# A change to a kernel

A Trainium2 kernel in Tile. Each change is traced through the code before it is run; then its result is given, and at the end why.

## The inputs

From the reference program:

~~~python
D_MODEL = 1024
BATCH = 1
SEQ = 1024
DEPTH = 1
A_HEADS = D_MODEL // 128
A_HEAD_DIM = 64
A_WIDTH = A_HEADS * A_HEAD_DIM
A_PATTERNS = ((128, 1), (512, 4), (2048, 16))
BLK = 128
NEG = -1e30
B_HEADS = D_MODEL // 256
B_EXPAND = 128
B_HEAD_V = 128
B_WIDTH_K = B_HEADS * B_EXPAND
B_WIDTH = B_HEADS * B_HEAD_V
B_CHUNK = 64
FFN_HIDDEN = ((8 * D_MODEL // 3 + 255) // 256) * 256
PLE_DIM = 256
EPS = 1e-6
IN_SIZES = (A_WIDTH, A_WIDTH, A_WIDTH,
            B_WIDTH_K, B_WIDTH_K, B_WIDTH, B_WIDTH,
            D_MODEL, D_MODEL)
IN_TOTAL = sum(IN_SIZES)
IN_SPLITS = [int(s) for s in np.cumsum(IN_SIZES)[:-1]]
kernel_name = "hybrid_dilated_attn_hgrn2_gated_merge"
_first_inputs = setup_inputs
_narrow_inputs = setup_inputs
_drawn_inputs = setup_inputs
def setup_inputs(seed: int = 0) -> dict:
    key = jax.random.key(seed)
    ks = jax.random.split(key, 20)
    nrm = lambda k, shape, fan_in: jax.random.normal(k, shape, jnp.float32) * (fan_in ** -0.5)
    gain = lambda k, shape: 1.0 + 0.01 * jax.random.normal(k, shape, jnp.float32)
    return {
        "x": jax.random.normal(ks[0], (BATCH, SEQ, D_MODEL), jnp.float32),
        "p": jax.random.normal(ks[1], (DEPTH, BATCH, SEQ, PLE_DIM), jnp.float32),
        "norm_mix": gain(ks[2], (DEPTH, D_MODEL)),
        "w_in": nrm(ks[3], (DEPTH, D_MODEL, IN_TOTAL), D_MODEL),
        "hg_lb": 0.1 * jax.random.normal(ks[4], (DEPTH + 1, B_WIDTH_K), jnp.float32),
        "hg_norm": gain(ks[5], (DEPTH, B_HEAD_V)),
        "w_a_up": nrm(ks[6], (DEPTH, A_WIDTH, D_MODEL), A_WIDTH),
        "w_b_up": nrm(ks[7], (DEPTH, B_WIDTH, D_MODEL), B_WIDTH),
        "w_out": nrm(ks[8], (DEPTH, D_MODEL, D_MODEL), D_MODEL),
        "norm_ffn": gain(ks[9], (DEPTH, D_MODEL)),
        "w_gu": nrm(ks[10], (DEPTH, D_MODEL, 2 * FFN_HIDDEN), D_MODEL),
        "w_down": nrm(ks[11], (DEPTH, FFN_HIDDEN, D_MODEL), FFN_HIDDEN),
        "norm_ple": gain(ks[12], (DEPTH, D_MODEL)),
        "w_pe": nrm(ks[13], (DEPTH, PLE_DIM, D_MODEL), PLE_DIM),
        "w_pg": nrm(ks[14], (DEPTH, D_MODEL, D_MODEL), D_MODEL),
        "norm_final": gain(ks[15], (D_MODEL,)),
    }
def setup_inputs(seed=0):
    import zlib
    import numpy as np
    out = dict(_first_inputs(seed))
    spreads = {}
    factors = {}
    for name, (base, spread) in spreads.items():
        noise = np.random.default_rng([zlib.crc32(name.encode()), seed]).standard_normal(out[name].shape)
        drawn = base * np.exp(spread * noise) if base else spread * noise
        out[name] = __import__('jax').numpy.asarray(drawn.astype(out[name].dtype))
    for name, factor in factors.items():
        out[name] = (out[name] * factor).astype(out[name].dtype)
    return out
def setup_inputs(seed=0):
    out = dict(_narrow_inputs(seed))
    wider = {'norm_mix': 8.82, 'hg_norm': 12.0, 'norm_ffn': 9.75, 'norm_ple': 12.0, 'norm_final': 6.44}
    for name, times in wider.items():
        mean = out[name].mean()
        out[name] = (mean + times * (out[name] - mean)).astype(out[name].dtype)
    return out
def setup_inputs(seed=0):
    import zlib
    import numpy as np
    out = dict(_drawn_inputs(seed))
    spreads = {}
    factors = {'norm_ple': 3.035}
    for name, (base, spread) in spreads.items():
        noise = np.random.default_rng([zlib.crc32(name.encode()), seed]).standard_normal(out[name].shape)
        drawn = base * np.exp(spread * noise) if base else spread * noise
        out[name] = __import__('jax').numpy.asarray(drawn.astype(out[name].dtype))
    for name, factor in factors.items():
        out[name] = (out[name] * factor).astype(out[name].dtype)
    return out
~~~

## The kernel

This version passes the check below. Parts that the changes do not touch are left out, as marked.

~~~python
import math
from collections import deque
from contextlib import ExitStack
from itertools import chain, islice
import numpy as np
import concourse.bass as bass
import concourse.tile as tile
from concourse import mybir
from concourse._compat import with_exitstack
F32 = mybir.dt.float32
F32R = mybir.dt.float32r
U8 = mybir.dt.uint8
AF = mybir.ActivationFunctionType
ALU = mybir.AluOpType
PSUM = bass.MemoryType.PSUM
DRAM = bass.MemoryType.DRAM
P = 128
S = 1024
D = 1024
KD = D // P
NTOK = S // P
AW = 512
NPAIR = 4
HB = 4
FH = 2816
NF = FH // P
ORDER = (1, 5, 7, 2, 3, 4, 6)
DOWN_ORDER = (1, 5, 2, 6, 3, 7, 4)
NH = NF // 2
PARTS = ((0, 4), (4, 4), (8, 3))
WARM = 12
NSTART, NTOGETHER = 4, 3
LEAD, EVERY = (1, 1), (1, 2)
Y_ROW, Y_PV, Y_START = (0.4, 0.9), (0.6, 0.8), 0.5
SCALE_A, SCALE_B = 0.9, (1.6, 1.3, 1.3, 1.3, 1.0)
EPS = 1e-6
LEVELS = (1, 2, 4, 8, 16, 32, 64)
V_MIX, V_FFN, V_PLE, V_FIN, V_LB0, V_LB1, V_HGN = 0, 8, 16, 24, 32, 36, 40
NVEC = 41
class Ring:
    count = 0
    def __init__(self, pool, tags):
        self.pool, self.tags, self.n = pool, list(tags), 0
    def next(self, shape, dtype, name):
        tag = self.tags[self.n % len(self.tags)]
        self.n += 1
        Ring.count += 1
        return self.pool.tile(list(shape), dtype, tag=tag, name=f"{name}_{Ring.count}")
class Then:
    def __init__(self, first, n, rest):
        self.rings = [first] * n + [rest]
    def next(self, *args):
        return (self.rings.pop(0) if len(self.rings) > 1 else self.rings[0]).next(*args)
class Filler:
    def __init__(self):
        self.queue, self.credit = deque(), 0.0
    def add(self, gen):
        self.queue.append(gen)
        return gen
    def step(self):
        gen = self.queue[0]
        try:
            return next(gen)
        except StopIteration:
            self.queue.popleft()
            return 0.0
    def run(self, us):
        self.credit += us
        while self.queue and self.credit > 0:
            self.credit -= self.step()
        if not self.queue:
            self.credit = 0.0
    def finish(self, gen=None):
        while self.queue if gen is None else gen in self.queue:
            self.step()
    def along(self, steps, scale):
        for us in steps:
            self.run(us * scale)
def drain(gen):
    for _ in gen:
        pass
def beside(steps, prep):
    for us in steps:
        next(prep, None)
        yield us
    drain(prep)
@with_exitstack
def block_kernel(ctx: ExitStack, tc: tile.TileContext, a: dict, out: bass.AP):
    nc = tc.nc
    pe, dve, act, pool = nc.tensor, nc.vector, nc.scalar, nc.gpsimd
    cp = ctx.enter_context(tc.tile_pool(name="cp", bufs=1))
    sm = ctx.enter_context(tc.tile_pool(name="sm", bufs=8))
    sb = ctx.enter_context(tc.tile_pool(name="sb", bufs=1))
    ps = ctx.enter_context(tc.tile_pool(name="ps", bufs=1, space=PSUM))
    dr = ctx.enter_context(tc.tile_pool(name="dr", bufs=1, space=DRAM))
    def ring(ids):
        return Ring(sb, [f"s{i}" for i in ids])
    def half_ring(ids):
        return Ring(sb, [f"h{i}" for i in ids])
    def pring(*tags):
        return Ring(ps, tags)
    ident = cp.tile([P, P], F32, name="ident")
    ones = cp.tile([P, P], F32, name="ones")
    lmask = cp.tile([P, len(LEVELS), P // 2], U8, name="lmask")
    vec = cp.tile([P, NVEC], F32, name="vec")
    eps = cp.tile([P, 1], F32, name="eps")
    ones_r = cp.tile([P, P], F32R, name="ones_r")
    dve.memset(ones, 1.0)
    act.copy(ones_r, ones)
    dve.memset(eps, EPS)
    def f32(t):
        return t.bitcast(F32)
    RAW, HI, LO = ring(range(0, 3)), ring(range(3, 6)), ring([8, 6, 7])
    def weight(src, shape, hi_ring=None, lo_ring=None):
        raw = RAW.next(shape, F32, "wr")
        nc.sync.dma_start(raw, src)
        hi = (hi_ring or HI).next(shape, F32R, "wh")
        lo = (lo_ring or LO).next(shape, F32R, "wl")
        pool.tensor_scalar(hi, raw, 1.0, 0.0, ALU.mult, ALU.add)
        dve.tensor_sub(lo, raw, f32(hi))
        return hi, lo
    def weight_parts(src, shape):
        raw, hi, lo = RAW.next(shape, F32, "wr"), HI.next(shape, F32R, "wh"), LO.next(shape, F32R, "wl")
        def part(j):
            ks = slice(4 * j, 4 * j + 4)
            nc.sync.dma_start(raw[:, ks], src[:, ks])
            pool.tensor_scalar(hi[:, ks], raw[:, ks], 1.0, 0.0, ALU.mult, ALU.add)
            dve.tensor_sub(lo[:, ks], raw[:, ks], f32(hi)[:, ks])
        return (hi, lo), part
    def gemm_steps(dst, w, x, c0, n, ks, first=True, last=True):
        hi, lo = w
        for k in ks:
            xh, xl = x[k]
            pe.matmul(dst, hi[:, k, :], xh[:, c0 : c0 + n], start=first and k == ks[0], stop=False)
            pe.matmul(dst, hi[:, k, :], xl[:, c0 : c0 + n], start=False, stop=False)
            pe.matmul(dst, lo[:, k, :], xh[:, c0 : c0 + n], start=False, stop=last and k == ks[-1])
            yield 3 * 0.214 * n / 512
    def gemm(*args, **kw):
        drain(gemm_steps(*args, **kw))
    def newton(y, acc, tmp):
        dve.tensor_mul(tmp, y, y)
        dve.scalar_tensor_tensor(tmp, tmp, -0.5, acc, op0=ALU.mult, op1=ALU.mult)
        return dve.scalar_tensor_tensor(y, tmp, 1.5, y, op0=ALU.add, op1=ALU.mult)
    def rstd_rep(dst, sq, bank, inv, t1, t2, first=True):
        pe.matmul(bank, ones, sq, start=first, stop=True)
        act.activation(dst, bank, AF.Abs_reciprocal_sqrt, bias=eps, scale=inv)
        read = act.activation(t1, bank, AF.Identity, bias=eps, scale=inv)
        return read, newton(dst, t1, t2)
    def split(src, hr, lr):
        h, l = hr.next([P, S], F32R, "h"), lr.next([P, S], F32R, "l")
        act.copy(h, src)
        dve.tensor_sub(l, src, f32(h))
        return h, l
    def split_gain(src, gcol, hi, lo):
        act.activation(hi, src, AF.Identity, scale=vec[:, gcol : gcol + 1])
        dve.scalar_tensor_tensor(lo, src, vec[:, gcol : gcol + 1], f32(hi), op0=ALU.mult, op1=ALU.subtract)
    halves = c0, c1 = slice(0, 512), slice(512, 1024)
    def block(slots, src, eng=dve):
        t = slots.next([P, 2, 512], F32R, "B")
        act.copy(t[:, 0], src)
        eng.tensor_sub(t[:, 1], src, f32(t)[:, 0])
        return t[:, 0], t[:, 1]
    def right_b11(f, i, n, slots):
        return block(slots, f[i][:, c0])
    def right_t1(f, i, n, slots, eng=dve):
        dve.tensor_sub(f[i][:, c0], f[i][:, c1], f[i][:, c0])
        return block(slots, f[i][:, c0], eng)
    def right_t3(f, i, n, slots, eng=dve):
        pool.tensor_sub(f[i][:, c1], f[i + n][:, c1], f[i][:, c1])
        return block(slots, f[i][:, c1], eng)
    def right_b21(f, i, n, slots):
        return block(slots, f[i + n][:, c0])
    def right_b22(f, i, n, slots):
        return block(slots, f[i + n][:, c1])
    def right_t4(f, i, n, slots, t2=None, eng=dve):
        if t2 is None:
            t2 = f[i + n][:, c1]
            pool.tensor_sub(t2, t2, f[i][:, c0])
        dve.tensor_sub(f[i + n][:, c0], f[i + n][:, c0], t2)
        return block(slots, f[i + n][:, c0], eng)
    def right_t2(f, i, n, slots, t2=None, eng=dve):
        return block(slots, f[i + n][:, c1] if t2 is None else t2, eng)
    RIGHT = {1: right_b11, 5: right_t1, 7: right_t3, 2: right_b21, 3: right_b22, 4: right_t4, 6: right_t2}
    def product_part(dst, q, right, more, first, last):
        for k, (bh, bl) in enumerate(right):
            end = last and k == len(right) - 1
            pe.matmul(dst, q[:, 0, k], bh, start=first and not more and k == 0, stop=False, skip_group_check=more)
            pe.matmul(dst, q[:, 0, k], bl, start=False, stop=False, skip_group_check=more)
            pe.matmul(dst, q[:, 1, k], bh, start=False, stop=end, skip_group_check=more)
    def winograd(units, qr, sr, after=()):
        def lefts():
            for src0, src1, n in units:
                w0, w1 = RAW.next([P, 2 * n, P], F32, "w0"), RAW.next([P, 2 * n, P], F32, "w1")
                nc.sync.dma_start(w0, src0)
                nc.sync.dma_start(w1, src1)
                a11, a12, a21, a22 = w0[:, :n], w0[:, n:], w1[:, :n], w1[:, n:]
                s12, s34 = sr.next([P, 2, n, P], F32, "s12"), sr.next([P, 2, n, P], F32, "s34")
                s1, s2, s3, s4 = s12[:, 0], s12[:, 1], s34[:, 0], s34[:, 1]
                pool.tensor_add(s1, a21, a22)
                pool.tensor_sub(s3, a11, a21)
                pool.tensor_sub(s2, s1, a11)
                pool.tensor_sub(s4, a12, s2)
                left = {1: a11, 2: a12, 3: s4, 4: a22, 5: s1, 6: s2, 7: s3}
                for m in ORDER:
                    q = qr.next([P, 2, n, P], F32R, "q")
                    act.copy(q[:, 0], left[m])
                    dve.tensor_sub(q[:, 1], left[m], f32(q)[:, 0])
                    yield q
        left_gen, ahead, unit_gen = chain(lefts(), after), [], iter(enumerate(units))
        banks = (pring("b0", "b1", "b2", "ov"), pring("pt0", "pt1", "sp"))
        def lead():
            ahead.extend(islice(left_gen, len(qr.tags) - len(ahead)))
        def next_left():
            lead()
            return ahead.pop(0)
        def product(dst, n, right, more):
            product_part(dst, next_left(), right[:n], more, True, True)
        def unit(right, tr):
            i, (_, _, n) = next(unit_gen)
            if i % 2 == 0:
                b1, b2, b3, b4 = (banks[0].next([P, 512], F32, "u") for _ in range(4))
            else:
                b1, b2 = (banks[1].next([P, 512], F32, "u") for _ in range(2))
                b34 = banks[1].next([P, 2, 512], F32, "u")
                b3, b4 = b34[:, 0], b34[:, 1]
            m, v = tr.next([P, 2, 512], F32, "m"), tr.next([P, 2, 512], F32, "v")
            bank = {1: b1, 2: b1, 3: b4, 4: b3, 5: b4, 6: b2, 7: b3}
            kept = {1: m[:, 0], 5: m[:, 1]}
            m57, u = v[:, 0], v[:, 1]
            for j in ORDER:
                product(bank[j], n, right[j], j in (2, 3, 4))
                if j in kept:
                    act.copy(kept[j], bank[j])
                if j == 7:
                    dve.tensor_add(m57, b3, kept[5])
                if j == 6:
                    dve.tensor_add(u, b2, kept[1])
                yield j, {2: b1, 3: b4, 4: b3, 7: m57, 6: u}.get(j)
        return unit, next_left, lead
    H = ring(range(9, 25))
    SQ = ring([47])
    MS = pring("pt0")
    TMP = ring([37, 38])
    EV = half_ring([0, 1, 2])
    sg_dram = dr.tile([16, P, S], F32, name="sg_dram")
    def gate_row(j):
        return (j % 2) * 8 + j // 2
    XR, SQT = ring(range(25, 33)), ring([39, 40])
# ... lines 249 to 251 left out
    scratch = cp.tile([P, 1], F32, name="scratch")
    act.activation(scratch, eps, AF.Square)
    warm = MS.next([P, 512], F32, "warm")
    for _ in range(WARM):
        pe.matmul(warm[:, :P], ones, ones, start=True, stop=True)
    w_start = [weight_parts(a["w_in"][20 + t], [P, KD, P]) for t in range(NTOGETHER)]
    both = ps.tile([P, 2, 512], F32, tag="sp", name="start")
    banks = [ps.tile([P, 512], F32, tag=t, name=f"start_{t}") for t in ("b0", "b1", "b2", "ov")]
    banks = [banks[:2], banks[2:], [both[:, 0], both[:, 1]]]
    TB = {5: (33, 34, 35, 36), 7: (41, 42, 43, 44), 4: (25, 26, 27, 45), 6: (32, 29, 30, 48)}
    right = {j: [None] * 4 for j in TB}
    def start_rights(j, i):
        for k in {5: (i,), 7: (i + 4,)}.get(j, ()):
            act.activation(xr8[k], xr8[k], AF.Identity, scale=vec[:, V_MIX + k : V_MIX + k + 1])
        right[j][i] = RIGHT[j](xr8, i, 4, ring([TB[j][i]]))
    def latest(engine):
        return next(i for i in reversed(nc.cur_bb.bb.instructions) if i.engine == engine)
    for k in range(KD):
        xr = XR.next([P, S], F32, "xr")
        h, l = H.next([P, S], F32R, "xh"), H.next([P, S], F32R, "xl")
        for c, cs in enumerate(halves if k == 0 else [slice(0, S)]):
            nc.sync.dma_start(xr[:, cs], a["xT"][k][:, cs])
            if k == 0:
# ... lines 275 to 292 left out
        for ((hi, lo), _), bs in zip(w_start, banks):
            for b, cs in zip(bs, halves):
                pe.matmul(b, hi[:, k, :], h[:, cs], start=k == 0, stop=False)
                pe.matmul(b, hi[:, k, :], l[:, cs], start=False, stop=False)
                pe.matmul(b, lo[:, k, :], h[:, cs], start=False, stop=k == KD - 1)
        if k == 6:
            nc.sync.dma_start(ident, a["ident"])
# ... lines 300 to 302 left out
    rs = ring([46]).next([P, S], F32, "rs")
    t1, t2 = TMP.next([P, S], F32, "t"), TMP.next([P, S], F32, "t")
    for c in range(2):
        cs = slice(c * 512, c * 512 + 512)
        scale_read, _ = rstd_rep(rs[:, cs], sqs[:, cs], MS.next([P, 512], F32, "ms"), 1.0 / D, t1[:, cs], t2[:, cs])
    with tc.issue_after(last_sum.ins):
        w_next = weight(a["w_in"][20 + NTOGETHER], [P, KD, P], ring([45]), ring([48]))
# ... lines 310 to 313 left out
    banks.append([ps.tile([P, 512], F32, tag=t, name=f"start_{t}") for t in ("pt1", "pt0")])
    for b, cs in zip(banks[-1], halves):
        gemm(b, w_next, xg, cs.start, 512, range(KD))
    GT = ring([37, 38, 39])
    for t, bs in enumerate(banks):
        ev = GT.next([P, S], F32, "gt")
        for c, cs in enumerate(halves):
            emptied = dve.tensor_mul(ev[:, cs], bs[c], rs[:, cs])
            first_emptied = emptied if t < 2 else first_emptied
        nc.sync.dma_start(sg_dram[gate_row(t)], ev)
    MM = pring("b0", "b1", "b2", "sp", "ov")
    QK, VR, PT = ring(range(25, 34)), ring([39, 37, 38, 40, 36, 2, 5, 7]), ring([45, 48])
    PR = (ring([34, 35]), ring(range(41, 45)))
    OT = half_ring([3])
    ya_dram = dr.tile([NPAIR, P, S], F32, name="ya_dram")
    yb_dram = dr.tile([HB, P, S], F32, name="yb_dram")
    qk_dram = dr.tile([2 * NPAIR, P, S], F32, name="qk_dram")
    hg_dram = {n: dr.tile([HB, P, S], F32, name=f"hg{n}_dram") for n in "fkqg"}
    def proj_chunk(dst, w, c):
        cs = slice(c * 512, c * 512 + 512)
        b = MM.next([P, 512], F32, "mm")
        yield from gemm_steps(b, w, xg, c * 512, 512, range(KD))
        dve.tensor_mul(dst, b, rs[:, cs])
    def qk_parts(p, h, res):
# ... lines 338 to 341 left out
        for cs in halves:
            raw = EV.next([P, 512], F32, "qr")
            for o in both:
                nc.sync.dma_start(raw[o], qk_dram[2 * p][rows, cs])
            yield
            act.copy(q[:, cs], raw)
            act.copy(kh[:, cs], f32(kl)[:, cs])
            yield
            dve.tensor_sub(q[64:, cs], raw[64:], f32(q)[64:, cs])
            dve.tensor_sub(kl[:, cs], f32(kl)[:, cs], f32(kh)[:, cs])
            yield
    def nat_gemm(b, wts, t):
        ts_ = slice(t * P, (t + 1) * P)
        for k in range(KD):
            hi, lo = wts[k // 4]
            xh, xl = xg[k]
            pe.matmul(b, xh[:, ts_], hi[:, k % 4, :], start=(k == 0), stop=False)
            pe.matmul(b, xh[:, ts_], lo[:, k % 4, :], start=False, stop=False)
            pe.matmul(b, xl[:, ts_], hi[:, k % 4, :], start=False, stop=(k == KD - 1))
            yield 3 * 0.107
    def v_gemm(half, vs):
        wts = [weight(a["w_v"][half, j], [P, 4, 256]) for j in range(2)]
        for t in range(NTOK):
# ... lines 365 to 374 left out
            )
    def gate_gemm(j, w=None):
        w = w or weight(a["w_in"][20 + j], [P, KD, P])
        for c in range(2):
            ev = EV.next([P, 512], F32, "gt")
            yield from proj_chunk(ev, w, c)
            nc.sync.dma_start(sg_dram[gate_row(j)][:, c * 512 : c * 512 + 512], ev)
    SEG = {1: (256,), 2: (256,), 3: (384,), 4: (512,), 5: (512, 256), 6: (512, 256), 7: (512, 384), 8: (512, 512)}
    def attend_rows(g, qkh, rows):
        q, kh, kl = qkh
        pr2 = None
        for i in range(4 * g, 4 * g + 4):
            n = (i + 1) * P
            sp = ps.tile([P, S], F32, tag="sp", name=f"sp{Ring.count}")
            k0 = 0
            for w in SEG[i + 1]:
                ks = slice(k0, k0 + w)
                pe.matmul(sp[:, ks], q[:, i * P : i * P + P], kh[:, ks], start=True, stop=False)
                pe.matmul(sp[:, ks], q[:, i * P : i * P + P], kl[:, ks], start=False, stop=True)
                k0 += w
# ... lines 395 to 401 left out
            m = sm.tile([P, 1], F32, tag="m", name="m")
            den = sm.tile([P, 1], F32, tag="den", name="den")
            rd = sm.tile([P, 1], F32, tag="rd", name="rd")
# ... lines 405 to 413 left out
    def attend_values(p, h, g, rows, vs):
        hh = (2 * p + h) % 4
        s_, o_ = slice(64 * h, 64 * h + 64), slice(64 - 64 * h, 128 - 64 * h)
        ov = ps.tile([P, 512], F32, tag="ov", name=f"ov{p}{h}{g}")
        nj = 4 * g + 4
        def pv(j, c0, pth):
            lv = vs[j // 2][:, j % 2, hh].rearrange("p a d -> p (a d)")
            pe.matmul(ov[:, c0:], lv, pth[:, 0, c0:], start=(j == 0), stop=False)
            pe.matmul(ov[:, c0:], lv, pth[:, 1, c0:], start=False, stop=(j == nj - 1))
        behind = None
        for j in range(nj):
            i0 = max(0, j - 4 * g)
            pt = ps.tile([P, 512], F32, tag=f"pt{j % 2}", name=f"pt{p}{h}{g}{j}")
# ... lines 427 to 442 left out
    def together(values, rows, lead, every):
        yield from islice(rows, lead)
        for n, us in enumerate(values):
            yield us
            if n % every == every - 1:
                yield from islice(rows, 1)
        yield from rows
    HP = pring("sp", "pt0", "pt1", "ov")
    VN = ring([39, 37, 38, 40])
    FR, QR, GR, KR = ring([25, 29]), ring([26, 30]), ring([27, 28]), ring([33, 34])
    GS, AR = ring([31, 32]), ring([41, 7])
    QD, KN, ST = ring([42, 43]), ring([44]), ring([45])
    N1, N2, N3 = ring([48]), ring([47]), ring([36])
    def ib_gemm(half, vn):
        wts = [weight(a["w_ib"][half, j], [P, 4, 256]) for j in range(2)]
        vn += [VN.next([P, 4, 256], F32, "vn") for _ in range(2)]
        for t in range(NTOK):
            b = MM.next([P, 512], F32, "mm")[:, :256]
            yield from nat_gemm(b, wts, t)
            act.activation(vn[t // 4][:, t % 4, :], b, AF.Identity, scale=rn[:, t : t + 1])
    def hg_parts(hd):
        res = {n: r.next([P, S], F32, n) for n, r in (("f", FR), ("k", KR), ("q", QR), ("g", GR))}
        for n, t in res.items():
            nc.sync.dma_start(t, hg_dram[n][hd])
        return res
# ... lines 468 to 482 left out
    def double(hl, res):
        view = lambda t: t.rearrange("p (n two h) -> p n two h", two=2, h=hl)
        whole = res["whole"][hl].rearrange("p (n two) -> p n two", two=2)
        kv, qv = view(res["k"]), view(res["qd"])
        eng = pool if hl == LEVELS[-1] else dve
        for t, half in ((kv, 0), (qv, 1)):
            by = whole[:, :, 1 - half : 2 - half]
            eng.tensor_mul(t[:, :, half, :], t[:, :, half, :], by if hl == 1 else by.to_broadcast([P, S // (2 * hl), hl]))
# ... lines 491 to 549 left out
        t1, t2 = N1.next([P, S], F32, "t1"), N2.next([P, S], F32, "t2")
# ... lines 551 to 568 left out
    lb, oml = cp.tile([P, HB], F32, name="lb"), cp.tile([P, HB], F32, name="oml")
    e0, e1 = cp.tile([P, HB], F32, name="e0"), cp.tile([P, HB], F32, name="e1")
# ... lines 571 to 579 left out
    dve.tensor_scalar(oml, lb, -1.0, 1.0, ALU.mult, ALU.add)
    right[1], right[2], right[3] = (
        [(h[:, cs], l[:, cs]) for h, l in xg[k0 : k0 + 4]] for k0, cs in ((0, c0), (4, c0), (4, c1))
    )
    for j in range(NTOGETHER + 1, NSTART):
        drain(gate_gemm(j))
    units = [(j, j + 1) for j in range(0, 20, 2)]
    proj_unit, _, proj_lead = winograd([(a["w_in"][i], a["w_in"][j], 4) for i, j in units], ring(range(3, 8)), Then(ring([40, 47]), 2, ring([28, 31])))
    with tc.issue_after(first_emptied.ins), tc.issue_after(scale_read.ins):
        proj_lead()
# ... lines 590 to 595 left out
    TG, EO = ring([37, 38, 39]), ring([40, 47, 8])
    def proj_dst(j):
        if j < 8:
            return qk_dram[j]
        return hg_dram["fg"[j % 2]][j // 2 - 4] if j < 16 else hg_dram["q"][j - 16]
    rn = cp.tile([P, NTOK], F32, name="rn")
    for tiles in units:
        done = dict(proj_unit(right, TG))
        e0, e1 = (EO.next([P, S], F32, "pj") for _ in range(2))
        dve.tensor_add(e0[:, c1], done[3], done[6])
        dve.tensor_add(e1[:, c0], done[4], done[6])
        pool.tensor_add(e1[:, c1], done[7], done[6])
        if tiles[0] < 8:
            dve.scalar_tensor_tensor(e0[:, c0], done[2], -0.125, rs[:, c0], op0=ALU.mult, op1=ALU.mult)
            dve.scalar_tensor_tensor(e0[:, c1], e0[:, c1], -0.125, rs[:, c1], op0=ALU.mult, op1=ALU.mult)
        else:
            dve.tensor_mul(e0[:, c0], done[2], rs[:, c0])
            dve.tensor_mul(e0[:, c1], e0[:, c1], rs[:, c1])
        pool.tensor_mul(e1, e1, rs)
        if 8 <= tiles[0] < 16:
            hd = tiles[0] // 2 - 4
            k = EO.next([P, S], F32, "k")
            act.activation(e0, e0, AF.Sigmoid)
            pool.tensor_scalar(e0, e0, oml[:, hd : hd + 1], lb[:, hd : hd + 1], ALU.mult, ALU.add)
            pool.tensor_scalar(k, e0, -1.0, 1.0, ALU.mult, ALU.add)
            nc.sync.dma_start(hg_dram["k"][hd], k)
            for cs in halves:
# ... lines 623 to 632 left out
    MA, YA = ring(range(17, 25)), ring(range(9, 17))
    ya, ma = [], []
    def gates_a(d0):
        for d in range(d0, d0 + 4):
            ma.append(MA.next([P, S], F32, "ma"))
            nc.sync.dma_start(ma[d], sg_dram[d])
        for m in ma[d0:]:
            act.activation(m, m, AF.Sigmoid)
    def ya_parts():
        for j in range(NPAIR):
            yr = RAW.next([P, S], F32, "yr")
            nc.sync.dma_start(yr, ya_dram[j])
            ya.append(split(yr, YA, YA))
        yield 0.0
    def merge_a(d):
        w = weight(a["w_up"][d][:, :4], [P, 4, P])
        if d % 4 == 0:
            gates_a(d)
        m = ma[d]
        for c, cs in enumerate(halves):
            b = MM.next([P, 512], F32, "mm")
            yield from gemm_steps(b, w, ya, c * 512, 512, range(4))
            dve.tensor_mul(m[:, cs], b, m[:, cs])
    fill = Filler()
    gates = iter(range(NSTART, 16))
    def add_gates(n=None):
        for j in islice(gates, n):
            fill.add(gate_gemm(j))
# ... lines 661 to 663 left out
    MM = pring("b0", "b1", "b2")
    NB = ring([47]).next([P, S], F32, "nb")
    nc.sync.dma_start(NB, a["nb"])
    drain(v_gemm(0, vs[0]))
    RAW, HI, LO = ring([0, 1]), ring([3, 4]), ring([8, 6])
# ... lines 669 to 672 left out
    groups = [(p, h, g) for p in range(NPAIR) for h in range(2) for g in range(2)]
    for (p, h, g), after in zip(groups, groups[1:] + [None]):
        if (p, h, g) == (2, 0, 0):
            fill.finish(v_last)
# ... lines 677 to 679 left out
        prep = iter(())
        if p + 1 < NPAIR and g == 1:
            prep = qk_parts(p + 1, h, qk)
        if p == 3 and (h, g) == (1, 0):
            hg = [hg_parts(0)]
        if p == 3 and (h, g) == (1, 1):
            prep = hg_start(hg[0])
        next_rows, ahead = [], iter(())
        if after:
            p1, h1, g1 = after
            ahead = attend_rows(g1, qk[p1, h1], next_rows)
        values = attend_values(p, h, g, rows, vs[p // 2])
        fill.along(beside(together(values, ahead, LEAD[g], EVERY[g]), prep), SCALE_A)
        rows = next_rows
    fill.finish(ib_last)
    RAW, HI, LO = ring([0, 1, 2]), ring([3, 4, 5]), ring([8, 6])
    def overlapped(hd):
        front = chain(hg_start(hg[hd]) if hd else (), hg_scores(hg[hd])) if hd < HB else iter(())
        if hd:
            for us in hg_output(hd - 1, vn[(hd - 1) // 2], **hg[hd - 1]):
                yield us
                yield from islice(front, 1)
        if hd + 1 < HB:
            hg.append(hg_parts(hd + 1))
        yield from front
# ... lines 705 to 713 left out
    MM = pring("b0", "b1", "b2", "sp", "pt0", "pt1", "ov")
    def mm():
        return MM.next([P, 512], F32, "mm")
    LO = ring([8, 6, 7])
    YB, SG, MH = ring([27, 33, 37, 39, 31, 32, 43, 44]), ring([35, 36, 34, 40]), ring(range(9, 25))
    yb, mx, later = [], [], []
    def split_half(src, hl, cs):
        act.copy(hl[0][:, cs], src[:, cs])
        dve.tensor_sub(hl[1][:, cs], src[:, cs], f32(hl[0])[:, cs])
    for j in range(HB):
        yr = RAW.next([P, S], F32, "yr")
        nc.sync.dma_start(yr, yb_dram[j])
        yb.append(split(yr, YB, YB))
    for d in range(KD):
# ... lines 728 to 732 left out
        for cs in halves:
            b = mm()
            gemm(b, w, yb, cs.start, 512, range(4))
            dve.tensor_mul(sb_[:, cs], b, sb_[:, cs])
            (dve if d > 4 else pool).tensor_add(sb_[:, cs], sb_[:, cs], ma[d][:, cs])
            later.append((sb_, hl, cs))
            if len(later) > 1:
                split_half(*later.pop(0))
        mx.append(hl)
    split_half(*later.pop())
    x1_dram = dr.tile([KD, P, S], F32, name="x1_dram")
    act_dram = dr.tile([NF, P, S], F32, name="act_dram")
    def pair(r, name):
        return [r.next([P, 512], F32, name) for _ in range(2)]
    def square(d, c, x, sums, sq_ring, eng):
        if d == 0:
            act.activation(sums[c], x, AF.Square)
        else:
            sq = sq_ring.next([P, 512], F32, "sq")
            act.activation(sq, x, AF.Square)
            eng.tensor_add(sums[c], sums[c], sq)
    def token_scale(rs, sums, tmps):
        for c in range(2):
            rstd_rep(rs[c], sums[c], mm(), 1.0 / D, tmps[0], tmps[1])
    RS = dict(zip(ORDER, [list(range(j, j + 4)) for j in (35, 39, 43, 9, 13, 17, 21)]))
    SUMS, RS2 = half_ring([0, 1]), half_ring([2, 3])
    XS, XG = ring([25, 26]), ring(range(27, 35))
    SLOTS = {j: ring(r) for j, r in RS.items()}
    sums = pair(SUMS, "sums")
    xs, right = [None] * KD, {j: [] for j in ORDER}
    for d in (0, 4, 1, 5, 2, 6, 3, 7):
        x = XS.next([P, S], F32, "x1")
        nc.sync.dma_start(x, a["xT"][d])
        w = weight(a["w_out"][d], [P, KD, P])
        bs = [mm(), mm()]
        if d == 0:
            for b, cs in zip(bs, halves):
                gemm(b, w, mx, cs.start, 512, range(KD - 1), last=False)
        for b, cs in zip(bs, halves):
            gemm(b, w, mx, cs.start, 512, range(KD - 1 if d == 0 else 0, KD), first=d > 0)
            dve.tensor_add(x[:, cs], b, x[:, cs])
        nc.sync.dma_start(x1_dram[d], x)
        g = XG.next([P, S], F32, "xg")
        xs[d] = g
        for c, cs in enumerate(halves):
            act.activation(g[:, cs], x[:, cs], AF.Identity, scale=vec[:, V_FFN + d : V_FFN + d + 1])
        for j in ORDER[:2] if d < 4 else ORDER[2:3]:
            right[j].append(RIGHT[j](xs, d % 4, 4, SLOTS[j]))
        if d >= 4:
            f = xs[d - 4]
            pool.tensor_sub(f[:, c0], g[:, c1], f[:, c0])
        for c, cs in enumerate(halves):
            square(d, c, x[:, cs], sums, RS2, pool)
    for j in ORDER[3:]:
        t2 = [(xs[i][:, c0],) if j in (4, 6) else () for i in range(4)]
        right[j] = [RIGHT[j](xs, i, 4, SLOTS[j], *t2[i]) for i in range(4)]
    first_dram = dr.tile([NH, P, 2, 512], F32, name="first_dram")
    second_dram = dr.tile([NH, P, 2, 512], F32, name="second_dram")
    t_dram = {j: dr.tile([NH, P, 512], F32, name=f"t{j}_dram") for j in (5, 7, 4, 6)}
    down_src = {1: first_dram[:, :, 0], 2: second_dram[:, :, 0], 3: second_dram[:, :, 1]}
    down_src.update({j: t for j, t in t_dram.items()})
    S_SLOTS = [ring([i]) for i in range(16, 22)]
    def down_lefts():
        need = {1: ((0, 0),), 5: ((1, 0), (1, 1)), 2: ((0, 1),), 6: ((0, 0),), 3: ((0, 1),), 7: ((0, 0), (1, 0)), 4: ((1, 1),)}
        sums = {}
        for j in DOWN_ORDER:
            for d in range(4):
                for p, (k0, n) in enumerate(PARTS):
                    raw = RAW.next([P, 2, n, P], F32, "w")
                    for i, (row, half) in enumerate(need[j]):
                        nc.sync.dma_start(raw[:, i], a[f"w_dn{p}"][d + 4 * row, half])
                    x, src = raw[:, 0], raw[:, 0]
                    if j == 5:
                        if p == 0:
                            sums[d, 0] = S_SLOTS[d].next([P, 2, n, P], F32, "s")
                        if p == 2 and d % 2 == 0:
                            sums[d, 2] = S_SLOTS[4 + d // 2].next([P, 2, n, P], F32, "s")
                    if j in (5, 6, 3):
                        src = sums[d - d % 2, 2][:, d % 2] if p == 2 else sums[d, 0][:, p]
                        if j == 5:
                            dve.tensor_add(src, x, raw[:, 1])
                        elif j == 6:
                            dve.tensor_sub(src, src, x)
                        else:
                            dve.tensor_sub(src, x, src)
                    if j == 7:
                        dve.tensor_sub(src, x, raw[:, 1])
                    q = QR.next([P, 2, n, P], F32R, "q")
                    act.copy(q[:, 0], src)
                    dve.tensor_sub(q[:, 1], src, f32(q)[:, 0])
                    yield q
    T, QR = ring([29, 30, 31, 34, 8]), ring(range(3, 8))
    ffn_unit, next_left, _ = winograd(
        [(a["w_gu"][2 * ft], a["w_gu"][2 * ft + 1], 4) for ft in range(NF)], QR, ring([47, 48]), down_lefts()
    )
    BT, TT, TH = ring([25, 26]), ring([27]), half_ring([0, 1])
    DOWN_SLOTS = ring([28, 32, 33] + RS[1] + RS[5]), ring(RS[7] + RS[2] + RS[3][:3])
    STAGE = ring([26, 27])
    def down_rights(n, right):
        for i0 in range(0, NH, 2):
            m = min(2, NH - i0)
            t = STAGE.next([P, 2, 512], F32, "st")
            nc.sync.dma_start(t[:, :m], down_src[DOWN_ORDER[n]][i0 : i0 + m].rearrange("i p t -> p i t"))
            for i in range(m):
                right.append(block(DOWN_SLOTS[n % 2], t[:, i]))
                yield
    rs, down_right = None, {n: [] for n in range(len(DOWN_ORDER))}
    for ft in range(NF):
        done = {}
        if ft == NF - 1:
            ahead = down_rights(0, down_right[0])
        for j, r in ffn_unit(right, T):
            done[j] = r
            if ft == NF - 1:
                for _ in islice(ahead, {1: 6, 5: 5}.get(j, 0)):
                    pass
            if j == 2 and rs is not None:
                gs = T.next([P, S], F32, "gs")
                dve.tensor_mul(gs[:, c0], r, rs[0])
                act.activation(gs[:, c0], gs[:, c0], AF.Silu)
        if rs is None:
            rs = pair(RS2, "rs")
            t = ring([33]).next([P, 2, 512], F32, "t")
            token_scale(rs, sums, [t[:, 0], t[:, 1]])
            gs = T.next([P, S], F32, "gs")
            dve.tensor_mul(gs[:, c0], done[2], rs[0])
            act.activation(gs[:, c0], gs[:, c0], AF.Silu)
        us = T.next([P, S], F32, "us")
        if ft >= NH:
            bt = BT.next([P, 2, 512], F32, "bt")
            nc.sync.dma_start(bt[:, 0], first_dram[ft - NH, :, 1])
            nc.sync.dma_start(bt[:, 1], t_dram[5][ft - NH])
        dve.tensor_add(gs[:, c1], done[3], done[6])
        dve.tensor_mul(gs[:, c1], gs[:, c1], rs[1])
        act.activation(gs[:, c1], gs[:, c1], AF.Silu)
        dve.tensor_add(us[:, c0], done[4], done[6])
        pool.tensor_add(us[:, c1], done[7], done[6])
        dve.tensor_mul(us[:, c0], us[:, c0], gs[:, c0])
        dve.tensor_mul(us[:, c1], us[:, c1], gs[:, c1])
        halves_of = us.rearrange("p (c t) -> p c t", c=2)
        if ft < NH:
            t1 = TH.next([P, 512], F32, "t1")
            nc.sync.dma_start(first_dram[ft], halves_of)
            dve.tensor_sub(t1, us[:, c1], us[:, c0])
            nc.sync.dma_start(t_dram[5][ft], t1)
        else:
            i = ft - NH
            nc.sync.dma_start(second_dram[i], halves_of)
            t23, t4 = TT.next([P, 2, 512], F32, "t23"), TH.next([P, 512], F32, "t4")
            dve.tensor_sub(t23[:, 0], us[:, c1], bt[:, 1])
            dve.tensor_sub(t4, us[:, c0], t23[:, 0])
            pool.tensor_sub(t23[:, 1], us[:, c1], bt[:, 0])
            nc.sync.dma_start(t_dram[6][i], t23[:, 0])
            nc.sync.dma_start(t_dram[4][i], t4)
            nc.sync.dma_start(t_dram[7][i], t23[:, 1])
    XA, KEEP, OUT = ring([29, 30, 31, 34, 16, 17, 18, 19]), [ring([22, 23]), ring([24, 25])], ring([8, 48])
    xa, sums, x3 = {}, pair(SUMS, "sums"), {}
    SQ2 = ring([47])
    X3 = ring(RS[7] + RS[2] + [13, 14, 15, 20, 21, 24, 25, 26])
    def bank_set(n):
        if n == 0:
            return [ps.tile([P, 512], F32, tag=t, name=f"dn{t}{Ring.count}") for t in ("b0", "b1", "b2", "ov")]
        two = ps.tile([P, 2, 512], F32, tag="sp", name=f"dnsp{Ring.count}")
        one = [ps.tile([P, 512], F32, tag=t, name=f"dn{t}{Ring.count}") for t in ("pt0", "pt1")]
        return [*one, two[:, 0], two[:, 1]]
    def kept_tiles(r, name):
        pairs = [r.next([P, 2, 512], F32, name) for _ in range(2)]
        return [pairs[d // 2][:, d % 2] for d in range(4)]
    def residual(i):
        xa[i] = XA.next([P, S], F32, "xa")
        nc.sync.dma_start(xa[i], x1_dram[i])
        return xa[i]
    def next_norm(i, c):
        if i not in x3:
            x3[i] = X3.next([P, S], F32R, "xh"), X3.next([P, S], F32R, "xl")
        x, cs = xa[i][:, halves[c]], halves[c]
        split_gain(x, V_PLE + i, x3[i][0][:, cs], x3[i][1][:, cs])
        square(i, c, x, sums, SQ2, pool)
    def down_result(j, d, b):
        if j == 1:
            act.copy(u[d], b)
        if j == 5:
            act.copy(m57[d], b)
        if j == 2:
            t = OUT.next([P, 512], F32, "t")
# ... lines 918 to 922 left out
        if j == 3:
            t = OUT.next([P, 512], F32, "t")
            dve.tensor_add(t, b, u[d])
            dve.tensor_mul(t, t, rs[1])
            dve.tensor_add(xa[d][:, c1], xa[d][:, c1], t)
        if j == 7:
            t, x = OUT.next([P, 512], F32, "t"), residual(d + 4)
            dve.tensor_add(m57[d], b, m57[d])
            dve.tensor_add(t, m57[d], u[d])
            dve.tensor_mul(t, t, rs[1])
            dve.tensor_add(x[:, c1], x[:, c1], t)
            dve.tensor_mul(u[d], u[d], rs[0])
            pool.tensor_add(x[:, c0], x[:, c0], u[d])
        if j == 4:
            t, x = OUT.next([P, 512], F32, "t"), xa[d + 4]
# ... lines 938 to 940 left out
    banks = {}
    for n, j in enumerate(DOWN_ORDER):
        if j in (1, 5, 6, 7):
            banks[j] = bank_set(1 if j == 5 else 0)
        b, more = banks[{2: 1, 3: 5, 4: 7}.get(j, j)], j in (2, 3, 4)
        ahead = down_rights(n + 1, down_right[n + 1]) if n + 1 < len(DOWN_ORDER) else iter(())
        for d in range(4):
            for p, (k0, m) in enumerate(PARTS):
                product_part(b[d], next_left(), down_right[n][k0 : k0 + m], more, p == 0, p == len(PARTS) - 1)
            down_result(j, d, b[d])
# ... lines 951 to 959 left out
    PX, PW = ring([41, 23, 47, 48]), ring([38, 42, 28, 7])
    WH, WL = ring([3, 4, 33, 35]), ring([5, 6, 36, 37])
    RF, T4 = ring([27, 22]), ring([8, 32, 39, 40])
    px = []
    for k in range(2):
        pr = RAW.next([P, S], F32, "pr")
        nc.sync.dma_start(pr, a["pT"][k])
        px.append(split(pr, PX, PX))
    wpe = [weight(a["w_pe"][j], [P, 2, 512], PW, PW) for j in range(2)]
    rs = None
    sumf, rf = RF.next([P, S], F32, "sumf"), RF.next([P, S], F32, "rf")
    def ple(d, w, c0, n):
# ... lines 972 to 974 left out
        gemm(b, w, x3, c0, n, range(KD))
        if rs is None:
            rs = pair(RS2, "rs3")
            token_scale(rs, sums, [T4.next([P, 512], F32, "t") for _ in range(2)])
        hi, lo = wpe[d // 4]
        o = (d % 4) * P
# ... lines 981 to 984 left out
        act.activation(t, t, AF.Sigmoid)
        if d == KD - 1 and c0 + n == S:
            act.activation(scratch, t[:, :1], AF.Abs_reciprocal_sqrt)
            g, t = t, T4.next([P, 512], F32, "t")[:, :n]
        else:
            g = t
        dve.tensor_mul(t, b2, g)
        x = xa[d][:, cs]
        dve.tensor_add(x, x, t)
        if d == 0:
            act.activation(sumf[:, cs], x, AF.Square)
        else:
            if d == KD - 1 and c0 + n == S:
                dve.tensor_mul(t, x, x)
            else:
                act.activation(t, x, AF.Square)
            if d < KD - 1:
                pool.tensor_add(sumf[:, cs], sumf[:, cs], t)
        act.activation(x, x, AF.Identity, scale=vec[:, V_FIN + d : V_FIN + d + 1])
        return t
    OS = ring([25, 26])
    later = []
    def finish(c0, n, t, last):
        cs = slice(c0, c0 + n)
        t1, t2 = (T4.next([P, 512], F32, "t")[:, :n] for _ in range(2))
        b = mm()[:, :n]
        pe.matmul(b, ones, sumf[:, cs], start=True, stop=False)
        rstd_rep(rf[:, cs], t, b, 1.0 / D, t1, t2, first=False)
        if last:
            for j in range(2):
                o = OS.next([P, 4, n], F32, "o")
                for d in range(4):
                    (pool if d == 3 else dve).tensor_mul(o[:, d, :], xa[4 * j + d][:, cs], rf[:, cs])
                nc.sync.dma_start(out[4 * j : 4 * j + 4, :, cs].rearrange("d p t -> p d t"), o)
            return
        def scaled(d):
            x = xa[d][:, cs]
            (pool if d % 2 else dve).tensor_mul(x, x, rf[:, cs])
            nc.sync.dma_start(out[d][:, cs], x)
        later.extend((scaled, d) for d in range(KD))
# ... lines 1025 to 1030 left out
    for c0, n in ((0, 512), (512, 256), (768, 256)):
# ... lines 1032 to 1037 left out
def _consts():
    r = np.arange(P)[:, None]
    col = np.arange(S)[None, :]
    off = (NTOK - 1 - col // P) * P + r - col % P
# ... lines 1042 to 1048 left out
        right = np.arange(P).reshape(-1, 2, h)[:, 1].reshape(1, -1)
        lm.append((s // (2 * h) == right // (2 * h)) & (s % (2 * h) < h))
    lm = np.stack(lm, 1)
    return nb, lm.astype(np.float32), np.eye(P, dtype=np.float32)
def _tiles(w):
    k, n = w.shape
    return np.ascontiguousarray(w.reshape(k // P, P, n // P, P).transpose(2, 1, 0, 3))
def _strips(w):
    return np.ascontiguousarray(w.reshape(2, 4, P, 2, 256).transpose(3, 0, 2, 1, 4))
# ... lines 1058 to 1064 left out
    gu = _tiles(i["w_gu"][0]).reshape(2, NF, P, KD, P).transpose(1, 0, 2, 3, 4).reshape(2 * NF, P, KD, P)
# ... lines 1066 to 1087 left out
def kernel(**inputs):
# ... lines 1089 to 1092 left out
    args = {
        k: nc.dram_tensor(k, v.shape, mybir.dt.from_np(v.dtype), kind="ExternalInput").ap() for k, v in arrays.items()
    }
    o = nc.dram_tensor("outT", (KD, P, S), F32, kind="ExternalOutput").ap()
# ... lines 1097 to 1102 left out
~~~

## The check

Each version is built for the chip and then run in the instruction-level simulator with its race detector on. The run must end, and the outputs must be finite and agree with the reference within bounds. A version can fail by a data race, a semaphore race, a deadlock, NaN or inf, wrong values, a read of memory that it has not written, or a refusal by the build. The simulator fills memory that was never written with NaN and refuses most reads of bytes that still belong to an earlier tile. Tile gives a tile its slot at its first write; tiles of one tag take their slots in the order in which the code first writes them, while other ready work may be reordered; a deadlock over slots is found when the kernel is built.

## Change 1, to the kernel above

~~~diff
--- before.py
+++ after.py
@@ -187,12 +187,21 @@
             pe.matmul(dst, q[:, 0, k], bh, start=first and not more and k == 0, stop=False, skip_group_check=more)
             pe.matmul(dst, q[:, 0, k], bl, start=False, stop=False, skip_group_check=more)
             pe.matmul(dst, q[:, 1, k], bh, start=False, stop=end, skip_group_check=more)
-    def winograd(units, qr, sr, after=()):
+    def winograd(units, qr, sr, after=(), early=False):
         def lefts():
-            for src0, src1, n in units:
-                w0, w1 = RAW.next([P, 2 * n, P], F32, "w0"), RAW.next([P, 2 * n, P], F32, "w1")
-                nc.sync.dma_start(w0, src0)
-                nc.sync.dma_start(w1, src1)
+            def load(src, n, name):
+                w = RAW.next([P, 2 * n, P], F32, name)
+                nc.sync.dma_start(w, src)
+                return w
+            def split_left(x, n):
+                q = qr.next([P, 2, n, P], F32R, "q")
+                act.copy(q[:, 0], x)
+                dve.tensor_sub(q[:, 1], x, f32(q)[:, 0])
+                return q
+            second = None
+            for i, (src0, src1, n) in enumerate(units):
+                w0 = second if early and i == 1 else load(src0, n, "w0")
+                w1 = load(src1, n, "w1")
                 a11, a12, a21, a22 = w0[:, :n], w0[:, n:], w1[:, :n], w1[:, n:]
                 s12, s34 = sr.next([P, 2, n, P], F32, "s12"), sr.next([P, 2, n, P], F32, "s34")
                 s1, s2, s3, s4 = s12[:, 0], s12[:, 1], s34[:, 0], s34[:, 1]
@@ -201,11 +210,11 @@
                 pool.tensor_sub(s2, s1, a11)
                 pool.tensor_sub(s4, a12, s2)
                 left = {1: a11, 2: a12, 3: s4, 4: a22, 5: s1, 6: s2, 7: s3}
-                for m in ORDER:
-                    q = qr.next([P, 2, n, P], F32R, "q")
-                    act.copy(q[:, 0], left[m])
-                    dve.tensor_sub(q[:, 1], left[m], f32(q)[:, 0])
-                    yield q
+                for m in ORDER[1:] if early and i == 1 else ORDER:
+                    yield split_left(left[m], n)
+                    if early and i == 0 and m == ORDER[1]:
+                        second = load(units[1][0], n, "w0")
+                        yield split_left(second[:, :n], n)
         left_gen, ahead, unit_gen = chain(lefts(), after), [], iter(enumerate(units))
         banks = (pring("b0", "b1", "b2", "ov"), pring("pt0", "pt1", "sp"))
         def lead():
@@ -760,7 +769,7 @@
     SLOTS = {j: ring(r) for j, r in RS.items()}
     sums = pair(SUMS, "sums")
     xs, right = [None] * KD, {j: [] for j in ORDER}
-    for d in (0, 4, 1, 5, 2, 6, 3, 7):
+    for d in range(KD):
         x = XS.next([P, S], F32, "x1")
         nc.sync.dma_start(x, a["xT"][d])
         w = weight(a["w_out"][d], [P, KD, P])
@@ -776,14 +785,14 @@
         xs[d] = g
         for c, cs in enumerate(halves):
             act.activation(g[:, cs], x[:, cs], AF.Identity, scale=vec[:, V_FFN + d : V_FFN + d + 1])
-        for j in ORDER[:2] if d < 4 else ORDER[2:3]:
+        if d >= 4:
+            t2 = xs[d - 4][:, c0]
+            pool.tensor_sub(t2, g[:, c1], t2)
+        for j in (1, 5) if d < 4 else (7,):
             right[j].append(RIGHT[j](xs, d % 4, 4, SLOTS[j]))
-        if d >= 4:
-            f = xs[d - 4]
-            pool.tensor_sub(f[:, c0], g[:, c1], f[:, c0])
         for c, cs in enumerate(halves):
             square(d, c, x[:, cs], sums, RS2, pool)
-    for j in ORDER[3:]:
+    for j in (2, 3, 4, 6):
         t2 = [(xs[i][:, c0],) if j in (4, 6) else () for i in range(4)]
         right[j] = [RIGHT[j](xs, i, 4, SLOTS[j], *t2[i]) for i in range(4)]
     first_dram = dr.tile([NH, P, 2, 512], F32, name="first_dram")
@@ -823,7 +832,7 @@
                     yield q
     T, QR = ring([29, 30, 31, 34, 8]), ring(range(3, 8))
     ffn_unit, next_left, _ = winograd(
-        [(a["w_gu"][2 * ft], a["w_gu"][2 * ft + 1], 4) for ft in range(NF)], QR, ring([47, 48]), down_lefts()
+        [(a["w_gu"][2 * ft], a["w_gu"][2 * ft + 1], 4) for ft in range(NF)], QR, ring([47, 48]), down_lefts(), early=True
     )
     BT, TT, TH = ring([25, 26]), ring([27]), half_ring([0, 1])
     DOWN_SLOTS = ring([28, 32, 33] + RS[1] + RS[5]), ring(RS[7] + RS[2] + RS[3][:3])
@@ -836,12 +845,15 @@
             for i in range(m):
                 right.append(block(DOWN_SLOTS[n % 2], t[:, i]))
                 yield
+    g0, g1 = ffn_unit(right, T), ffn_unit(right, T)
+    begun = [next(g0), next(g0)], [next(g1)]
+    first_units = [chain(begun[0], g0), chain(begun[1], g1)]
     rs, down_right = None, {n: [] for n in range(len(DOWN_ORDER))}
     for ft in range(NF):
         done = {}
         if ft == NF - 1:
             ahead = down_rights(0, down_right[0])
-        for j, r in ffn_unit(right, T):
+        for j, r in first_units.pop(0) if first_units else ffn_unit(right, T):
             done[j] = r
             if ft == NF - 1:
                 for _ in islice(ahead, {1: 6, 5: 5}.get(j, 0)):
~~~

### Trace

1. The diff, hunk by hunk.
- `winograd` gains `early=False`. `lefts` gains `load` (RAW ring) and `split_left` (qr ring), and `second` may hold unit 1's `w0`.
- The left loop: with `early`, unit 1's left 1 is made after unit 0's left 5 and skipped in unit 1.
- The `w_out` loop runs d = 0..7 instead of 0,4,1,5,2,6,3,7. This touches XS (s25, s26), XG (s27 to s34), SLOTS, and `mm()` banks.
- The in-place T2 (`t2 = xs[d - 4][:, c0]`) moves ahead of right 7. The `j` lists become literal.
- `ffn_unit` is built with `early=True`.
- `g0` and `g1` are begun before the `ft` loop: two products of unit 0, one of unit 1. This touches T (s29, s30, s31, s34, s8) and banks b0, ov and pt0.

2. Does the left stream still match consumption? With `ORDER` = (1,5,7,2,3,4,6), the stream is u0:1, u0:5, u1:1, u0:7,2,3,4,6, u1:5,7,2,3,4,6, then u2 whole. Consumption is `next(g0), next(g0)` (1, 5), `next(g1)` (u1:1), then the rest of g0, then the rest of g1. They agree. `second[:, :n]` is a11, which is `left[1]`. Values match.

3. Are the raw loads and q slots safe? Loads run u0w0, u0w1, u1w0, u1w1, as before, over the three RAW slots s0 to s2. u1w1 takes u0w0's slot after left 6 of unit 0 was emitted, and a12, the last direct reader of w0, was emitted at left 2. The q ring has five slots. `lead` fills `len(qr.tags) - len(ahead)`, so a sixth q is made only after the first was popped and its `product_part` emitted. SR's s47 and s48 are taken by unit 1 only after unit 0's last left. No q or raw tile is overtaken.

4. Does the new d order alter values? For d = 0..3, lists 1 and 5 are appended at i = 0..3. `right_t1` leaves b12 - b11 in `f[i][:, c0]`. For d = 4..7, T2 is `g[:, c1]` minus that, written in c0. `right_t3` then writes c1 of the same tile from `f[i + n][:, c1]` and c1. The halves differ, so swapping the two pool operations alters nothing. `sums` starts at d == 0 in both orders, and `(2, 3, 4, 6)` equals `ORDER[3:]`. `w_out[d]` and `xT[d]` are paired by d. The XG slots now hold d = 0..7 in s27..s34; every reader of them is emitted before the units begin. The values stand.

5. T slots. Unit 0: m = s29, v = s30. Unit 1 begun: m = s31, v = s34. Then unit 0's gs = s8 and us = s29. Slot s29 was unit 0's m, whose last readers are the adds at j == 7 and j == 6, emitted before us is written. Unit 1: gs = s30, formerly unit 0's v, whose readers `done[6]` and `done[7]` are in trip ft = 0. Its us = s31 was unit 1's m, finished at j == 6. Unit 2: m = s34, v = s8, both past their readers. A middle trip uses four consecutive slots of five, as before. No cycle arises here.

6. PSUM at the begun units. Unit 0 takes b1 = "b0", b2 = "b1", b3 = "b2", b4 = "ov". Unit 1 takes b1 = "pt0", b2 = "pt1", b34 = "sp". `next(g1)` emits only product 1, into `bank[1]` = b1, so "pt0" gets its slot at that write. "pt1" is first written at unit 1's j = 6 and "sp" at its j = 5; both are later in the code. Unit 1's pt0 tile stays live: product 2 adds into it, and its value is read at ft = 1 by `dve.tensor_mul(gs[:, c0], r, rs[0])` for j == 2.

7. Does anything between `next(g1)` and that read ask for "pt0"? At ft = 0, after all of unit 0, `rs is None` and `token_scale(rs, sums, ...)` runs. It calls `mm()` twice, for c = 0 and 1. Which tags come out depends on the count on `MM = pring("b0", "b1", "b2", "sp", "pt0", "pt1", "ov")`, seven tags counted from zero.
- The merge loop over d: `b = mm()` for two halves, 8 trips, 16 calls.
- The `w_out` loop: `bs = [mm(), mm()]`, 8 trips, 16 calls, unchanged by the order.
- Calls before `token_scale`: 32. `square`, `block` and the rights take no bank, and the winograd banks come from their own rings.
32 mod 7 = 4, which is "pt0". 33 mod 7 = 5, which is "pt1".

8. Can left-out lines shift this count? Lines 728 to 732, inside the merge loop, are not shown. The names used after them and not set in the printed lines are `w`, `sb_` and `hl`, which come from the weight, SG and MH rings, not PSUM. The passing version also fits 32: at its `token_scale`, unit 0 holds b0, b2 and ov with results not yet read (`done[2]`, `done[4]`, `done[3]`), so only "b1", "sp", "pt0" and "pt1" could be given there. The count of the printed lines lands on two of them.

9. Following pt0. The code writes tag "pt0" first as unit 1's b1 (at `next(g1)`), then as `token_scale`'s bank for c = 0 via `pe.matmul(bank, ones, sq, start=first, stop=True)`. The pool has bufs=1, and tiles of one tag get their slot in code order, so that matmul needs unit 1's b1 released. Its release needs every accessor, including the multiplication at ft = 1. That multiplication reads `rs[0]`, which `rstd_rep` writes through `act.activation(dst, bank, ...)` from the very bank that waits. So `token_scale`'s matmul waits for the release of b1, the release waits for the gs multiplication, and the multiplication waits for `rs[0]`. Reordering cannot break this cycle, because it consists of data dependences and a single slot.

10. Could "pt0" offer another slot? The pool is `tc.tile_pool(name="ps", bufs=1, space=PSUM)`, so there is one slot per tag. In the old code unit 1 first wrote pt0 only after trip ft = 0, when `token_scale` had read its bank and released it; the early start reversed that order.

11. Remaining places. `token_scale`'s second bank, "pt1", is free, since unit 1 first writes it at j = 6. The s33 scratch tile follows XG's d = 6, whose readers are all emitted. For proj, `early` is False and the left order is as before. The last units and `down_lefts` chain unchanged, because the total number of lefts is the same. No new operand form appears: matmuls into PSUM, ACT copies, DVE `tensor_sub`, and pool operations on SBUF only.

12. Weighing. Streams, values and SBUF slots close. The one fault is the PSUM tag "pt0", held by the begun unit 1 while `token_scale`, which that unit's result needs, asks for it. It is certain on every schedule, given the count of 32. The forecast is that a cycle over slots will be found at build.

Verdict before the run: it deadlocks (chance of passing: 4 in 100).

### Result

The version deadlocked.

~~~text
DeadlockException: Deadlock detected!
Tile mm_1009_7706 (needed by I-7707, InstMatmult from kernel.py::145) is waiting for a slot of tag 'pt0' of pool 'ps' (bufs=1); all of that tag's slots are held by u_992_7597.
Tile w0_1055_8046 (needed by I-8047, InstDMACopy from kernel.py::194) is waiting for a slot of tag 's0' of pool 'sb' (bufs=1); all of that tag's slots are held by w1_1017_7769.
Tile w1_1056_8048 (needed by I-8049, InstDMACopy from kernel.py::194) is waiting for a slot of tag 's1' of pool 'sb' (bufs=1); all of that tag's slots are held by w0_1036_7907.
Tile q_1033_7859 (needed by I-7860, InstTensorCopy from kernel.py::198) is waiting for a slot of tag 's6' of pool 'sb' (bufs=1); all of that tag's slots are held by q_1015_7751.
Tile q_1034_7875 (needed by I-7876, InstTensorCopy from kernel.py::198) is waiting for a slot of tag 's7' of pool 'sb' (bufs=1); all of that tag's slots are held by q_1020_7777.
Tile u_993_7598 (needed by I-7828, InstMatmult from kernel.py::187) is waiting for a slot of tag 'pt1' of pool 'ps' (bufs=1); all of that tag's slots are held by mm_1010_7713.
Tile u_1027_7853 (needed by I-7862, InstMatmult from kernel.py::187) is waiting for a slot of tag 'b0' of pool 'ps' (bufs=1); all of that tag's slots are held by u_975_7535.
Tile m_1031_7857 (needed by I-7890, InstTensorCopy from kernel.py::242) is waiting for a slot of tag 's34' of pool 'sb' (bufs=1); all of that tag's slots are held by v_996_7601.
Tile w0_1075_8186 (needed by I-8187, InstDMACopy from kernel.py::194) is waiting for a slot of tag 's2' of pool 'sb' (bufs=1); all of that tag's slots are held by w1_1037_7909.
Tile s34_1039_7912 (needed by I-7914, InstTensorTensor from kernel.py::209) is waiting for a slot of tag 's48' of pool 'sb' (bufs=1); all of that tag's slots are held by s34_1019_7772.
Tile q_1042_7935 (needed by I-7936, InstTensorCopy from kernel.py::198) is waiting for a slot of tag 's5' of pool 'sb' (bufs=1); all of that tag's slots are held by q_1024_7825.
[cut]
~~~

## Trying a fix

Steps 7 and 9 found this fault. `mm_1009_7706` is `token_scale`'s first bank; `u_992_7597`, holding 'pt0', is unit 1's begun b1. Its reader needs `rs[0]`. The repair supplies tags free of both begun units, "sp" and "pt1", and keeps later `MM` positions.

~~~diff
--- before.py
+++ after.py
@@ -761,7 +761,8 @@
             act.activation(sq, x, AF.Square)
             eng.tensor_add(sums[c], sums[c], sq)
-    def token_scale(rs, sums, tmps):
+    def token_scale(rs, sums, tmps, banks=None):
         for c in range(2):
-            rstd_rep(rs[c], sums[c], mm(), 1.0 / D, tmps[0], tmps[1])
+            bank = banks.next([P, 512], F32, "mm") if banks else mm()
+            rstd_rep(rs[c], sums[c], bank, 1.0 / D, tmps[0], tmps[1])
     RS = dict(zip(ORDER, [list(range(j, j + 4)) for j in (35, 39, 43, 9, 13, 17, 21)]))
     SUMS, RS2 = half_ring([0, 1]), half_ring([2, 3])
@@ -866,5 +867,6 @@
             rs = pair(RS2, "rs")
             t = ring([33]).next([P, 2, 512], F32, "t")
-            token_scale(rs, sums, [t[:, 0], t[:, 1]])
+            token_scale(rs, sums, [t[:, 0], t[:, 1]], pring("sp", "pt1"))
+            MM.n += 2
             gs = T.next([P, S], F32, "gs")
             dve.tensor_mul(gs[:, c0], done[2], rs[0])
~~~

Unit 0's unread results hold b0, b2 and ov, and unit 1 holds pt0. Unit 1 writes "sp" at j = 5 and "pt1" at j = 6, both after `token_scale` in the code, so both banks can be read and released first. `MM.n` still reaches 34, leaving the later calls on their former tags. No PSUM is added. The remaining risk is a second fault in the begun units or the new left order; the recounted T, RAW and q slots show none. Chance of passing: 90 in 100.

The patched version passed the check.

The run confirms that tags "sp" and "pt1" break the cycle; the patched version was not run on a chip. The patch cures the fault and keeps the early start. It gives up one overlap: unit 1's product 5, in "sp", must now wait until the first scale bank has been read. `MM.n += 2` only keeps the later bank order, and no run tested it alone. "MM.n still reaches 34" counts on no `mm()` call in left-out lines 728 to 732.

## Why change 1 failed

The deciding rule is one slot per tag, given in the order of first writes. It comes from `bufs=1` and the check's description, and the deadlock confirms it: a bank written early must not be followed, before its last read, by a request on the same tag whose result that read needs.

Before the change, unit 1 first wrote "pt0" in trip `ft` = 1, in code order after `token_scale`, so the scale banks could always be read and released first.

On a chip. The build stops while the instructions are being ordered, so no program exists and nothing reaches a chip.

The trace in hindsight. Steps 7 and 9 decided it, and they hold: the printed 16 + 16 = 32 calls of `mm()` leave index 4 of the `MM` ring, "pt0". Step 8's side argument, that only four tags could be given in the passing version, goes too far: the last read of "b2", `dve.tensor_add(us[:, c0], done[4], done[6])`, needs no `rs`, so by the stated rules it could be moved ahead and free that bank. Step 8 also leaned on left-out lines of the merge loop, which could have held another `mm()` call; the result settles which tags were drawn, since the message shows the two scale banks on 'pt0' and 'pt1'. Step 5's slots fit the message as well: `m_1031` of unit 2 waits for 's34', held by `v_996` of unit 1. The left order, the new d order and the pool swap of steps 2 to 4 are unchanged in the patched version, which passed.

To carry over. When a change makes the first write to a tile of a single-slot tag earlier, list every later tile request on that tag that now comes before the tile's last read, rotating rings included, and check that no read or write of the earlier tile needs, directly or through other work, a value made in a requested tile.
